# A change to a kernel

A Trainium2 kernel in Tile for eight cores. Each change is traced through the code before it is run; then its result is given, and at the end why.

## The inputs

From the reference program:

~~~python
D_MODEL = 1024
BATCH = 1
SEQ = 1024
DEPTH = 1
CHUNK = 64
D_MIX = D_MODEL
GDN_HEADS = 4
GDN_HEAD_DIM = 128
GDN_WIDTH = GDN_HEADS * GDN_HEAD_DIM
SC_WIDTH = D_MIX - GDN_WIDTH
SC_GROUPS = 8
GDN_CONV = 4
SC_CONV = 3
D_FF = -(-8 * D_MODEL // (3 * 256)) * 256
RMS_EPS = 1e-6
L2_EPS = 1e-6
Q_OFF = 0
K_OFF = GDN_WIDTH
V_OFF = 2 * GDN_WIDTH
Z_OFF = 3 * GDN_WIDTH
A_OFF = 4 * GDN_WIDTH
BETA_OFF = A_OFF + GDN_HEADS
SCB_OFF = BETA_OFF + GDN_HEADS
SCC_OFF = SCB_OFF + SC_WIDTH
SCH_OFF = SCC_OFF + SC_WIDTH
D_IN = SCH_OFF + SC_WIDTH
kernel_name = "hybrid_gdn_shortconv_adaln_block"
_drawn_inputs = setup_float32
def setup_float32(seed: int = 0) -> dict:
    key = jax.random.key(0)
    ks = jax.random.split(key, 20)
    f32 = jnp.float32
    nrm = lambda k, shape, scale: jax.random.normal(k, shape, f32) * scale
    dt = jnp.exp(jax.random.uniform(ks[8], (DEPTH, GDN_HEADS), f32, math.log(1e-3), math.log(1e-1)))
    return {
        "x": nrm(ks[0], (BATCH, SEQ, D_MODEL), 1.0),
        "c": nrm(ks[1], (BATCH, D_MODEL), 1.0),
        "w_ada": nrm(ks[2], (DEPTH, D_MODEL, 6 * D_MODEL), 0.5 * D_MODEL ** -0.5),
        "b_ada": nrm(ks[3], (DEPTH, 6 * D_MODEL), 0.02),
        "norm1_w": 1.0 + nrm(ks[4], (DEPTH, D_MODEL), 0.02),
        "w_in": nrm(ks[5], (DEPTH, D_MODEL, D_IN), D_MODEL ** -0.5),
        "conv_qkv_w": nrm(ks[6], (DEPTH, GDN_CONV, 3 * GDN_WIDTH), GDN_CONV ** -0.5),
        "A_log": jnp.log(jax.random.uniform(ks[7], (DEPTH, GDN_HEADS), f32, 1.0, 16.0)),
        "dt_bias": dt + jnp.log(-jnp.expm1(-dt)),
        "gdn_norm_w": 1.0 + nrm(ks[9], (DEPTH, GDN_HEAD_DIM), 0.02),
        "conv_short_w": nrm(ks[10], (DEPTH, SC_CONV, SC_WIDTH), SC_CONV ** -0.5),
        "w_out": nrm(ks[11], (DEPTH, D_MIX, D_MODEL), D_MIX ** -0.5),
        "norm2_w": 1.0 + nrm(ks[12], (DEPTH, D_MODEL), 0.02),
        "w_gate": nrm(ks[13], (DEPTH, D_MODEL, D_FF), D_MODEL ** -0.5),
        "w_up": nrm(ks[14], (DEPTH, D_MODEL, D_FF), D_MODEL ** -0.5),
        "w_down": nrm(ks[15], (DEPTH, D_FF, D_MODEL), D_FF ** -0.5),
        "norm_f_w": 1.0 + nrm(ks[16], (D_MODEL,), 0.02),
    }
def setup_float32(seed=0):
    import zlib
    import numpy as np
    out = dict(_drawn_inputs(seed))
    spreads = {}
    factors = {'norm1_w': 5.691, 'gdn_norm_w': 64.0, 'norm2_w': 53.549, 'norm_f_w': 8.744}
    for name, (base, spread) in spreads.items():
        noise = np.random.default_rng([zlib.crc32(name.encode()), seed]).standard_normal(out[name].shape)
        drawn = base * np.exp(spread * noise) if base else spread * noise
        out[name] = __import__('jax').numpy.asarray(drawn.astype(out[name].dtype))
    for name, factor in factors.items():
        out[name] = (out[name] * factor).astype(out[name].dtype)
    return out
def setup_inputs():
    return {k: jnp.asarray(v).astype(jnp.bfloat16) for k, v in setup_float32(0).items()}
~~~

## The kernel

This version passes the check below.

~~~python
import numpy as np
import ml_dtypes
import concourse.bass as bass
from concourse import mybir
ACT = mybir.ActivationFunctionType
ALU = mybir.AluOpType
AX = mybir.AxisListType
BF = mybir.dt.bfloat16
F32 = mybir.dt.float32
P = 128
LEVELS = (1, 2, 4, 8, 16, 32, 64)
def input_shard_spec():
    eight = ("core_a", "core_b", "hbm")
    return {"w_ada": (None, eight, None), "c": (None, eight)}
def _constants():
    i = np.arange(P)
    r, c = i[:, None], i[None, :]
    upper = (r <= c).astype(np.float32)
    mats = [
        (r == c).astype(np.float32),
        upper,
        -upper,
        np.where(c >= r, 0.0, -1e30),
        np.where(r > c, 0.0, -1e30),
    ]
    for s in LEVELS:
        same = (r // (2 * s)) == (c // (2 * s))
        mats.append((same & (r % (2 * s) >= s) & (c % (2 * s) < s)).astype(np.float32))
    return np.concatenate(mats, axis=1).astype(ml_dtypes.bfloat16)
def kernel(tc, ins, outs):
    nc = tc.nc
    V, S, G, T = nc.vector, nc.scalar, nc.gpsimd, nc.tensor
    groups = [list(range(8))]
    with tc.sbuf_pool(name="sb", bufs=1) as sb, tc.sbuf_pool(name="wst", bufs=1) as wst, \
            tc.psum_pool(name="ps", bufs=1) as pp:
        def ps(shape, dt=F32):
            return pp.tile(shape, dt, name="g", tag="g", bufs=4)
        def bank(tag, shape, dt=F32):
            return pp.tile(shape, dt, name=tag, tag=tag, bufs=1)
        bulk = []
        def load(out, in_, after=None, depth=3):
            d = nc.sync.dma_start(out=out, in_=in_)
            for prev in ([bulk[-depth]] if len(bulk) >= depth else []) + ([after] if after is not None else []):
                tc.add_manual_dep(
                    d.ins, prev.ins.name,
                    mybir.DependencyInfo(mybir.DependencyClass.Sync, mybir.DependencyReason.DATA),
                    reason="bounded DMA queue",
                )
            bulk.append(d)
            return d
        S.preload_act_table_set("natural_log_exp_and_others")
        const_np = _constants()
        ncm = const_np.shape[1]
        cdram = nc.inline_tensor(const_np, name="cmats")
        cm = sb.tile([P, ncm], BF, name="cm")
        wa = wst.tile([P, 2048], BF, name="wa")
        nc.sync.dma_start(out=wa[:], in_=ins["w_ada"][0, :, 0:2048])
        ccol = sb.tile([P, 1], BF, name="ccol")
        S.dma_start(out=ccol[:], in_=ins["c"][0, :].rearrange("(p o) -> p o", o=1))
        S.dma_start(out=cm[:, 0:P], in_=cdram[:, 0:P])
        pid = nc.sync.partition_id()
        xt = sb.tile([P, 1024], BF, name="xt")
        nc.sync.dma_start(out=xt[:], in_=ins["x"][0, bass.ds(pid * P, P), :])
        xh = sb.tile([4, 1024], BF, name="xh")
        nc.sync.dma_start(out=xh[:], in_=ins["x"][0, bass.ds(((pid + 7) & 7) * P + 124, 4), :])
        par = sb.tile([P, P], BF, name="par")
        V.memset(par[:], 0.0)
        row = lambda ap: ap.rearrange("(r f) -> r f", f=P)
        S.dma_start(out=par[0:48, :], in_=row(ins["b_ada"][0]))
        S.dma_start(out=par[48:56, :], in_=row(ins["norm1_w"][0]))
        S.dma_start(out=par[64:112, :], in_=row(ins["conv_qkv_w"][0].rearrange("j n -> (j n)")))
        G.dma_start(out=par[56:64, :], in_=row(ins["norm2_w"][0]))
        G.dma_start(out=par[112:124, :], in_=row(ins["conv_short_w"][0].rearrange("j n -> (j n)")))
        G.dma_start(out=par[124:125, :], in_=ins["gdn_norm_w"][0:1, :])
        dta = sb.tile([P, 8], BF, name="dta")
        G.dma_start(out=dta[:, 0:4], in_=ins["dt_bias"][0:1, :].to_broadcast([P, 4]))
        G.dma_start(out=dta[:, 4:8], in_=ins["A_log"][0:1, :].to_broadcast([P, 4]))
        mask_dram = nc.inline_tensor(
            np.array([[0.0]] + [[1.0]] * 7, dtype=np.float32), name="hmask")
        hm = sb.tile([P, 1], F32, name="hm")
        nc.sync.dma_start(out=hm[:], in_=mask_dram[bass.ds(pid, 1), :].to_broadcast([P, 1]))
        win = ins["w_in"][0].rearrange("(k p) n -> p k n", p=P)
        wab = sb.tile([P, 8, 8], BF, name="wab")
        nc.sync.dma_start(out=wab[:], in_=win[:, :, 2048:2056])
        def wtile():
            return wst.tile([P, 8, 512], BF, name="win", tag="win", bufs=10)
        def load_win(c0, after=None):
            t = wtile()
            load(t[:, 0:4, :], win[:, 0:4, c0:c0 + 512], after)
            load(t[:, 4:8, :], win[:, 4:8, c0:c0 + 512], after)
            return t
        ones = sb.tile([P, P], BF, name="ones")
        V.memset(ones[:], 1.0)
        nones = sb.tile([P, P], BF, name="nones")
        V.memset(nones[:], -1.0)
        o128 = sb.tile([P, P], BF, name="o128")
        V.memset(o128[:], 1.0 / 128)
        o1024 = sb.tile([P, P], BF, name="o1024")
        V.memset(o1024[:], 1.0 / 1024)
        ceps = sb.tile([P, P], BF, name="ceps")
        V.memset(ceps[:], 2.0 ** -13)
        eps6 = sb.tile([P, 1], F32, name="eps6")
        V.memset(eps6[:], 1e-6)
        epsq = sb.tile([P, 1], F32, name="epsq")
        V.memset(epsq[:], 128e-12)
        mhalf = sb.tile([P, 4], F32, name="mhalf")
        V.memset(mhalf[:], -0.5)
        Q = sb.tile([P, 6, 2, 2, P], BF, name="Q", tag="big6")
        V.memset(Q[:], 0.0)
        Sl = sb.tile([P, 8, 64], BF, name="Sl")
        V.memset(Sl[:, 0, :], 0.0)
        def bc_h(m, n=4):
            return m.unsqueeze(1).to_broadcast([P, n, P])
        dump = bank("q1", [P, 4, P])
        def warm(n):
            for _ in range(n):
                T.matmul(dump[:], ones[:], bc_h(nones[:]), start=True, stop=True, skip_group_check=True)
        warm(7)
        ident = cm[:, 0:P]
        Um = cm[:, P:2 * P]
        nU = cm[:, 2 * P:3 * P]
        maskT = cm[:, 3 * P:4 * P]
        maskS = cm[:, 4 * P:5 * P]
        lvl = {s: cm[:, (5 + i) * P:(6 + i) * P] for i, s in enumerate(LEVELS)}
        ce = sb.tile([P, 1], F32, name="ce")
        S.activation(ce[:], ccol[:], ACT.Exp, scale=-1.0)
        V.tensor_scalar(ce[:], ce[:], 1.0, None, ALU.add)
        V.reciprocal(ce[:], ce[:])
        cact = sb.tile([P, 1], BF, name="cact")
        V.tensor_tensor(cact[:], ccol[:], ce[:], ALU.mult)
        def ada_send(pa, n, nm):
            st = sb.tile([P, n], F32, name=nm + "s")
            cp = V.tensor_copy(st[:], pa[:])
            al = sb.tile([P, 8, n], F32, name=nm + "a")
            with tc.collective(replica_groups=groups, shared_outs=[al[:]], sems=1) as cc:
                (rv,) = cc.sems
                inc = cc.remote_dma_broadcast_einops(al[:], st[:], remote_sem=rv, repeat="R p f -> S p R f")
                cc.wait_inc(rv, inc, acquire=[al[:]])
            return al, cp
        pa1 = ps([P, 16])
        for j in range(16):
            T.matmul(pa1[:, j:j + 1], wa[:, j * P:(j + 1) * P], cact[:], start=True, stop=True)
        al1, cp1 = ada_send(pa1, 16, "m1")
        w_k = load_win(512)
        load(cm[:, P:ncm], cdram[:, P:ncm], after=cp1)
        w_v = load_win(1024)
        w_q = load_win(0)
        wa2 = wtile()[:].rearrange("p k n -> p (k n)")
        load(wa2, ins["w_ada"][0, :, 2048:6144])
        w_z = load_win(1536)
        w_sc = load_win(2056 + 512)
        w_sh = load_win(2056 + 1024)
        w_sb = load_win(2056)
        nf = sb.tile([P, 1024], BF, name="nf")
        load(nf[:], ins["norm_f_w"].rearrange("(o n) -> o n", o=1).to_broadcast([P, 1024]))
        wo = [wtile(), wtile()]
        woutv = ins["w_out"][0].rearrange("(k p) n -> p k n", p=P)
        for hf in range(2):
            for kh in (1, 0):
                load(wo[hf][:, 4 * kh:4 * kh + 4, :], woutv[:, 4 * kh:4 * kh + 4, hf * 512:(hf + 1) * 512])
        scr = sb.tile([P, 1024], BF, name="scr")
        ssx = sb.tile([P, 2], F32, name="ssx")
        S.activation(scr[0:4, :], xh[:], ACT.Square, accum_out=ssx[0:4, 1:2])
        S.activation(scr[:], xt[:], ACT.Square, accum_out=ssx[:, 0:1])
        rsx = sb.tile([P, 2], F32, name="rsx")
        for i, n in ((1, 4), (0, P)):
            S.activation(rsx[0:n, i:i + 1], ssx[0:n, i:i + 1], ACT.Ln, scale=1.0 / 1024, bias=eps6[0:n])
            S.activation(rsx[0:n, i:i + 1], rsx[0:n, i:i + 1], ACT.Exp, scale=-0.5)
        nea = sb.tile([P, 4], F32, name="nea")
        S.activation(nea[:], dta[:, 4:8], ACT.Exp)
        pp_ = ps([P, P], BF)
        T.transpose(pp_[:], par[:], ident)
        parT = sb.tile([P, P], F32, name="parT")
        V.tensor_copy(parT[:], pp_[:])
        tap = sb.tile([P, 48], F32, name="tap")
        V.tensor_scalar(tap[:], parT[:, 64:112], 0.5, None, ALU.mult)
        warm(4)
        dgq = sb.tile([P, 3, 16, P], BF, name="dgq", tag="big12")
        dgs = sb.tile([P, 12, P], BF, name="dgs")
        def diag(gi, j, i, eng=V):
            c = j * 12 + gi * 4 + i
            if eng is S:
                S.activation(dgq[:, gi, j * 4 + i, :], ident, ACT.Copy, scale=tap[:, c:c + 1])
            else:
                eng.tensor_scalar(dgq[:, gi, j * 4 + i, :], ident, tap[:, c:c + 1], None, ALU.mult)
        xn = sb.tile([P, 1024], BF, name="xn", tag="n2")
        V.tensor_scalar(xh[:], xh[:], rsx[0:4, 1:2], None, ALU.mult)
        V.tensor_scalar(xn[:], xt[:], rsx[:, 0:1], None, ALU.mult)
        pt = [ps([P, 4, 132], BF) for _ in range(2)]
        for k in range(8):
            T.transpose(pt[k // 4][:, k % 4, 0:4], xh[:, k * P:(k + 1) * P], cm[0:4, 0:4])
        for k in range(8):
            T.transpose(pt[k // 4][:, k % 4, 4:132], xn[:, k * P:(k + 1) * P], ident)
        warm(5)
        for j in range(4):
            for i in range(4):
                diag(1, j, i)
        for j in range(4):
            for i in range(4):
                diag(2, j, i, G)
        mod1 = sb.tile([P, 16], F32, name="mod1")
        V.tensor_reduce(out=mod1[:], in_=al1[:].rearrange("p r f -> p f r"), op=ALU.add, axis=AX.X)
        V.tensor_tensor(mod1[:], mod1[:], parT[:, 0:16], ALU.add)
        G1 = sb.tile([P, 8], F32, name="G1")
        V.scalar_tensor_tensor(G1[:], mod1[:, 8:16], 1.0, parT[:, 48:56], ALU.add, ALU.mult)
        hT = sb.tile([P, 8, 132], BF, name="hT")
        for k in (0, 4, 1, 5, 2, 6, 3, 7):
            if k < 4:
                V.tensor_scalar(hT[:, k, :], pt[0][:, k, :], G1[:, k:k + 1], mod1[:, k:k + 1], ALU.mult, ALU.add)
            else:
                S.activation(hT[:, k, :], pt[1][:, k - 4, :], ACT.Identity, scale=G1[:, k:k + 1], bias=mod1[:, k:k + 1])
        V.tensor_scalar(hT[:, :, 0:4], hT[:, :, 0:4], hm[:], None, ALU.mult)
        KO = (0, 4, 1, 5, 2, 6, 3, 7)
        def run(gen):
            for _ in gen:
                pass
        def g_mm(dst, w, i, halo):
            for n, k in enumerate(KO):
                T.matmul(dst, w[:, k, i * P:(i + 1) * P], hT[:, k, 0 if halo else 4:132], start=n == 0, stop=n == 7)
                if n == 3:
                    yield
        def g_proj_halo(w, o):
            for pr in range(2):
                t = ps([P, 2, 132])
                for i in range(2):
                    yield from g_mm(t[:, i, :], w, 2 * pr + i, True)
                    if i == 0:
                        yield
                if pr == 0:
                    S.activation(o[:, 0:2, :], t[:], ACT.Copy)
                else:
                    V.tensor_copy(o[:, 2:4, :], t[:])
                yield
        def g_proj_plain(w, t):
            for i in range(4):
                yield from g_mm(t[:, i, :], w, i, False)
                yield
        def conv_mm(t, psb, gi, i, ti):
            for j in range(4):
                T.matmul(t[:, ti, :], dgq[:, gi, j * 4 + i, :], psb[:, i, 1 + j:129 + j], start=j == 0, stop=j == 3)
        tht = [sb.tile([P, 4, P], F32, name=f"tht{i}") for i in range(2)]
        nth = [0]
        def silu2(o, t, n, scale):
            th = tht[nth[0] % 2]
            nth[0] += 1
            S.activation(th[:, 0:n, :], t, ACT.Tanh, scale=scale)
            V.scalar_tensor_tensor(o, th[:, 0:n, :], 1.0, t, ALU.add, ALU.mult)
        def g_conv_silu(psb, gi, o):
            t = ps([P, 4, P])
            for i in range(4):
                conv_mm(t, psb, gi, i, i)
                yield
            silu2(o[:], t[:], 4, 1.0)
            yield
        pab = bank("q0", [P, 8])
        for n, k in enumerate(KO):
            T.matmul(pab[:], hT[:, k, 4:132], wab[:, k, :], start=n == 0, stop=n == 7)
        ga = sb.tile([P, 4], F32, name="ga")
        V.tensor_tensor(ga[:], pab[:, 0:4], dta[:, 0:4], ALU.add)
        be = sb.tile([P, 4], F32, name="be")
        gm = sb.tile([P, 4], F32, name="gm")
        V.scalar_tensor_tensor(gm[:], ga[:], -1.0, ga[:], ALU.mult, ALU.max)
        S.activation(be[:], pab[:, 4:8], ACT.Exp, scale=-1.0)
        S.activation(gm[:], gm[:], ACT.Exp, scale=-1.0)
        S.activation(gm[:], gm[:], ACT.Ln, bias=1.0)
        S.preload_act_table_set("exp_and_others")
        V.scalar_tensor_tensor(gm[:], ga[:], 0.0, gm[:], ALU.max, ALU.add)
        gf = sb.tile([P, 4], F32, name="gf")
        V.scalar_tensor_tensor(gf[:], gm[:], -1.0, nea[:], ALU.mult, ALU.mult)
        ghl = sb.tile([P, 2, 4], BF, name="ghl")
        V.tensor_copy(ghl[:, 0, :], gf[:])
        V.tensor_tensor(ghl[:, 1, :], gf[:], ghl[:, 0, :], ALU.subtract)
        gU = sb.tile([P, 2, 4, P], BF, name="gU")
        for i in range(2):
            V.tensor_tensor(gU[:, i], bc_h(Um), ghl[:, i, :].unsqueeze(2).to_broadcast([P, 4, P]), ALU.mult)
        pk = sb.tile([P, 4, 132], BF, name="pk")
        run(g_proj_halo(w_k, pk))
        V.tensor_scalar(be[:], be[:], 1.0, None, ALU.add)
        beta = sb.tile([P, 4], F32, name="beta")
        V.reciprocal(beta[:], be[:])
        nbeta = sb.tile([P, 4], F32, name="nbeta")
        V.tensor_scalar(nbeta[:], beta[:], -1.0, None, ALU.mult)
        gb = [ghl[:, i, :].unsqueeze(2).to_broadcast([P, 4, P]) for i in range(2)]
        E = sb.tile([P, 4, P], BF, name="E")
        ET = sb.tile([P, 4, P], BF, name="ET")
        egcb = sb.tile([P, 4, P], BF, name="egcb")
        egct = sb.tile([P, 4], F32, name="egct")
        eglc = sb.tile([P, 4], F32, name="eglc")
        kT = sb.tile([P, 4, P], BF, name="kT")
        ksq = sb.tile([P, 4, P], BF, name="ksq")
        tk = []
        pD = bank("i0", [P, 4, P])
        T.matmul(pD[:], Um, gb[0], start=True, stop=False)
        T.matmul(pD[:], Um, gb[1], start=False, stop=False)
        T.matmul(pD[:], nones[:], gU[:, 0], start=False, stop=False)
        T.matmul(pD[:], nones[:], gU[:, 1], start=False, stop=False)
        T.matmul(pD[:], ident, bc_h(maskS), start=False, stop=True)
        for g in range(2):
            t = ps([P, 2, P])
            for i in range(2):
                conv_mm(t, pk, 1, 2 * g + i, i)
            tk.append(t)
        for g in range(2):
            hs = slice(2 * g, 2 * g + 2)
            silu2(kT[:, hs, :], tk[g][:], 2, 1.0)
            G.tensor_tensor(ksq[:, hs, :], kT[:, hs, :], kT[:, hs, :], ALU.mult)
        S.activation(E[:], pD[:], ACT.Exp)
        pDT = bank("q0", [P, 4, P])
        T.matmul(pDT[:], nU, gb[0], start=True, stop=False)
        T.matmul(pDT[:], nU, gb[1], start=False, stop=False)
        T.matmul(pDT[:], ones[:], gU[:, 0], start=False, stop=False)
        T.matmul(pDT[:], ones[:], gU[:, 1], start=False, stop=False)
        T.matmul(pDT[:], ident, bc_h(maskT), start=False, stop=True)
        pgc = bank("q1", [P, 4])
        T.matmul(pgc[:], Um, ghl[:, 0, :], start=True, stop=False)
        T.matmul(pgc[:], Um, ghl[:, 1, :], start=False, stop=True)
        nar = sb.tile([P, 4], F32, name="nar")
        s1 = sb.tile([P, 4], F32, name="s1")
        rec = sb.tile([P, 4], F32, name="rec")
        X = sb.tile([P, 4, P], BF, name="X")
        Xm = sb.tile([P, 7, 4, P], BF, name="Xm", tag="act7")
        pG, pss = [], []
        for g in range(2):
            t = ps([P, 2, P])
            for hh in range(2):
                h = 2 * g + hh
                T.matmul(t[:, hh, :], kT[:, h, :], kT[:, h, :], start=True, stop=True)
            pG.append(t)
        for g in range(2):
            t = bank(f"i{1 - g}", [P, 2])
            for hh in range(2):
                h = 2 * g + hh
                T.matmul(t[:, hh:hh + 1], ksq[:, h, :], ones[:, 0:1], start=True, stop=True)
            pss.append(t)
        S.activation(ET[:], pDT[:], ACT.Exp)
        S.activation(egct[:], pgc[:], ACT.Exp)
        TW = [sb.tile([P, 2, 2, P], BF, name=f"TW{g}") for g in range(2)]
        for g in range(2):
            hs = slice(2 * g, 2 * g + 2)
            V.tensor_scalar(s1[:, hs], pss[g][:], 1e-6, None, ALU.add)
            V.reciprocal(rec[:, hs], s1[:, hs])
            V.tensor_tensor(nar[:, hs], rec[:, hs], nbeta[:, hs], ALU.mult)
            for hh in range(2):
                h = 2 * g + hh
                V.scalar_tensor_tensor(X[:, h, :], pG[g][:, hh, :], nar[:, h:h + 1], E[:, h, :], ALU.mult, ALU.mult)
            V.tensor_tensor(Xm[:, 0, hs], X[:, hs], bc_h(lvl[1], 2), ALU.mult)
            V.tensor_tensor(Xm[:, 1, hs], X[:, hs], bc_h(lvl[2], 2), ALU.mult)
            V.tensor_tensor(TW[g][:, 0], Xm[:, 0, hs], bc_h(ident, 2), ALU.add)
        fillers = []
        def F(n):
            while n > 0 and fillers:
                try:
                    next(fillers[0])
                    n -= 1
                except StopIteration:
                    fillers.pop(0)
        vT = sb.tile([P, 4, P], BF, name="vT")
        qT = sb.tile([P, 4, P], BF, name="qT")
        pv = sb.tile([P, 4, 132], BF, name="pv")
        pq = sb.tile([P, 4, 132], BF, name="pq")
        ktok = sb.tile([P, 4, P], BF, name="ktok")
        nkw = sb.tile([P, 4, P], BF, name="nkw")
        kd = sb.tile([P, 4, P], BF, name="kd")
        vv = sb.tile([P, 4, P], BF, name="vv")
        narE = sb.tile([P, 4], F32, name="narE")
        br = sb.tile([P, 4], F32, name="br")
        eglI = sb.tile([P, 4, P], BF, name="eglI")
        qsq = sb.tile([P, 4, P], BF, name="qsq")
        qd = sb.tile([P, 4, P], BF, name="qd")
        attn = sb.tile([P, 4, P], BF, name="attn")
        zs = sb.tile([P, 4, P], BF, name="zs")
        yT = sb.tile([P, 8, P], BF, name="yT")
        pc = sb.tile([P, 4, 132], BF, name="pc")
        uc = sb.tile([P, 4, 132], BF, name="uc")
        sbb = sb.tile([P, 4, P], BF, name="sbb")
        xT = sb.tile([P, 8, P], BF, name="xT")
        box = {}
        def f_ktok():
            ptk = ps([P, 4, P], BF)
            for h in range(4):
                T.transpose(ptk[:, h, :], kT[:, h, :], ident)
            S.activation(ktok[:], ptk[:], ACT.Copy)
            yield
            pR = ps([P, 4, P])
            T.matmul(pR[:], ones[:], gU[:, 0], start=True, stop=False)
            T.matmul(pR[:], ones[:], gU[:, 1], start=False, stop=True)
            S.activation(egcb[:], pR[:], ACT.Exp)
            S.activation(eglc[:], pR[:, :, P - 1], ACT.Exp)
            yield
        def f_vv():
            ptv = ps([P, 4, P], BF)
            for h in range(4):
                T.transpose(ptv[:, h, :], vT[:, h, :], ident)
            yield
            V.tensor_tensor(vv[:], ptv[:], br[:].unsqueeze(2).to_broadcast([P, 4, P]), ALU.mult)
            yield
        def f_diagq():
            for j in range(4):
                for i in range(4):
                    diag(0, j, i, V)
                yield
        def f_attn():
            S.activation(qsq[:], qT[:], ACT.Square, scale=1.024)
            V.tensor_tensor(qd[:], qT[:], egcb[:], ALU.mult)
            pKQ = ps([P, 4, P])
            for h in range(4):
                T.matmul(pKQ[:, h, :], kT[:, h, :], qT[:, h, :], start=True, stop=True)
            V.tensor_tensor(attn[:], pKQ[:], ET[:], ALU.mult)
            yield
        def f_ada2():
            pa2 = ps([P, 32])
            for j in range(32):
                T.matmul(pa2[:, j:j + 1], wa2[:, j * P:(j + 1) * P], cact[:], start=True, stop=True)
                if j % 8 == 7:
                    yield
            box["al2"], _ = ada_send(pa2, 32, "m2")
            yield
        def f_z():
            t = ps([P, 4, P])
            yield from g_proj_plain(w_z, t)
            silu2(zs[:], t[:], 4, 0.5)
            V.tensor_scalar(zs[:], zs[:], parT[:, 124:125], 0.5, ALU.mult, ALU.mult)
            yield
        def f_sh():
            for pr in range(2):
                t = ps([P, 2, 132])
                for i in range(2):
                    yield from g_mm(t[:, i, :], w_sh, 2 * pr + i, True)
                    if i == 0:
                        yield
                V.tensor_tensor(uc[:, 2 * pr:2 * pr + 2, :], t[:], pc[:, 2 * pr:2 * pr + 2, :], ALU.mult)
                yield
        def f_sb():
            t = ps([P, 4, P])
            yield from g_proj_plain(w_sb, t)
            S.activation(sbb[:], t[:], ACT.Copy)
            yield
        def f_scconv():
            t = ps([P, 4, P])
            for i in range(4):
                for j in range(3):
                    T.matmul(t[:, i, :], dgs[:, j * 4 + i, :], uc[:, i, 2 + j:130 + j], start=j == 0, stop=j == 2)
                yield
            V.tensor_tensor(yT[:, 4:8, :], t[:], sbb[:], ALU.mult)
            yield
        def f_xT():
            px = ps([P, 8, P], BF)
            for k in range(8):
                T.transpose(px[:, k, :], xt[:, k * P:(k + 1) * P], ident)
                if k % 4 == 3:
                    yield
            S.activation(xT[:], px[:], ACT.Copy)
            yield
        fillers += [g_proj_halo(w_v, pv), g_conv_silu(pv, 2, vT), f_vv(), f_diagq(),
                    g_proj_halo(w_q, pq), g_conv_silu(pq, 0, qT), f_attn(), f_ada2()]
        for g in range(2):
            hs = slice(2 * g, 2 * g + 2)
            q0 = bank(f"q{g}", [P, 2, P])
            for hh in range(2):
                T.matmul(q0[:, hh, :], Xm[:, 0, 2 * g + hh, :], ident, start=True, stop=True)
            V.tensor_tensor(TW[g][:, 1], q0[:], bc_h(ident, 2), ALU.add)
        run(f_ktok())
        for i in range(2, 7):
            G.tensor_tensor(Xm[:, i], X[:], bc_h(lvl[LEVELS[i]]), ALU.mult)
        G.tensor_tensor(br[:], s1[:], mhalf[:], ALU.pow)
        G.tensor_tensor(br[:], br[:], beta[:], ALU.mult)
        G.tensor_tensor(narE[:], nar[:], egct[:], ALU.mult)
        G.tensor_tensor(nkw[:], ktok[:], narE[:].unsqueeze(2).to_broadcast([P, 4, P]), ALU.mult)
        G.tensor_tensor(kd[:], ktok[:], ET[:, :, P - 1:P].to_broadcast([P, 4, P]), ALU.mult)
        G.tensor_tensor(eglI[:], bc_h(ident), eglc[:].unsqueeze(2).to_broadcast([P, 4, P]), ALU.mult)
        qb = [bank(f"q{g}", [P, 128]) for g in range(2)]
        ib = [bank(f"i{g}", [P, 256]) for g in range(2)]
        F(2)
        for li in range(1, 7):
            s = LEVELS[li]
            nb = 64 // s
            half = lambda ap, b: ap.rearrange("p (b t i) -> p b t i", t=2, i=s)[:, :, b, :]
            for g in range(2):
                qp = qb[g][:].rearrange("p (h b i) -> p h b i", h=2, i=s)
                for hh in range(2):
                    T.matmul(qp[:, hh], Xm[:, li, 2 * g + hh, :], half(TW[g][:, 1, hh, :], 1), start=True, stop=True)
                qall = Q[:, li - 1, g].rearrange("p h c -> p (h c)")
                S.activation(half(qall, 1), qb[g][:].rearrange("p (b i) -> p b i", i=s), ACT.Copy)
            F(2)
            for g in range(2):
                tw = TW[g]
                qs = Q[:, li - 1, g]
                tp = ib[g][:].rearrange("p (t h b i) -> p t h b i", t=2, h=2, i=s)
                if li < 6:
                    for hh in range(2):
                        T.matmul(tp[:, 1, hh], tw[:, 0, hh, :], half(qs[:, hh, :], 1), start=True, stop=True)
                for hh in range(2):
                    T.matmul(tp[:, 0, hh], qs[:, hh, :], half(tw[:, 0, hh, :], 0), start=True, stop=True)
                for t in ((1, 0) if li < 6 else (0,)):
                    dst = half(tw[:, t].rearrange("p h c -> p (h c)"), t)
                    src = ib[g][:, 128 * t:128 + 128 * t].rearrange("p (b i) -> p b i", i=s)
                    V.tensor_tensor(dst, dst, src, ALU.add)
            F(2)
        Pk = sb.tile([P, 4, P], BF, name="Pk")
        for g in range(2):
            t = bank(f"q{g}", [P, 2, P])
            for hh in range(2):
                T.matmul(t[:, hh, :], TW[g][:, 0, hh, :], kd[:, 2 * g + hh, :], start=True, stop=True)
            if g == 0:
                V.tensor_copy(Pk[:, 0:2, :], t[:])
            else:
                S.activation(Pk[:, 2:4, :], t[:], ACT.Copy)
        ABs = sb.tile([P, 4, 2, 192], BF, name="ABs")
        pab_ = [[ps([P, 2, 192]) for e in range(2)] for g in range(2)]
        for g in range(2):
            for e in range(2):
                for hh in range(2):
                    T.matmul(pab_[g][e][:, hh, 0:P], ident, eglI[:, 2 * g + hh, :], start=hh == 0, stop=False, skip_group_check=True)
        for g in range(2):
            for e in range(2):
                for hh in range(2):
                    h = 2 * g + hh
                    T.matmul(pab_[g][e][:, hh, 0:P], nkw[:, h, :], Pk[:, h, :], start=False, stop=False, skip_group_check=True)
                    T.matmul(pab_[g][e][:, hh, P:192], Pk[:, h, :], vv[:, h, 64 * e:64 * e + 64], start=False, stop=hh == 1, skip_group_check=True)
            V.tensor_copy(ABs[:, 2 * g:2 * g + 2, 0, :], pab_[g][0][:])
            S.activation(ABs[:, 2 * g:2 * g + 2, 1, :], pab_[g][1][:], ACT.Copy)
        rx = sb.tile([P, 8, 192], BF, name="rx")
        def a2a(dst, src):
            with tc.collective(replica_groups=groups, shared_outs=[dst], sems=1) as cc:
                (rv,) = cc.sems
                inc = cc.remote_dma_broadcast_einops(dst, src, remote_sem=rv, rearrange="R P S F -> S P R F")
                cc.wait_inc(rv, inc, acquire=[dst])
        a2a(rx[:], ABs[:].rearrange("p h e f -> p (h e) f"))
        for j in range(12):
            G.tensor_scalar(dgs[:, j, :], ident, parT[:, 112 + j:113 + j], None, ALU.mult)
        fillers += [f_z(), g_proj_halo(w_sc, pc), f_sh(), f_sb(), f_scconv()]
        F(1000)
        PA = sb.tile([P, 4, P], BF, name="PA")
        tpa = ps([P, 4, P])
        for h in range(4):
            T.matmul(tpa[:, h, :], TW[h // 2][:, 0, h % 2, :], attn[:, h, :], start=True, stop=True)
        S.activation(PA[:], tpa[:], ACT.Copy)
        run(f_xT())
        oA = sb.tile([P, 4, P], BF, name="oA")
        pOA = ps([P, 4, P])
        for h in range(4):
            T.matmul(pOA[:, h, :], ident, qd[:, h, :], start=True, stop=False)
            T.matmul(pOA[:, h, :], nkw[:, h, :], PA[:, h, :], start=False, stop=True)
        V.tensor_copy(oA[:], pOA[:])
        pO = [bank(f"q{g}", [P, 2, P]) for g in range(2)]
        for g in range(2):
            for hh in range(2):
                T.matmul(pO[g][:, hh, :], vv[:, 2 * g + hh, :], PA[:, 2 * g + hh, :], start=hh == 0, stop=False, skip_group_check=True)
        pW = [bank("i1", [P, 4, P]), ps([P, 4, P])]
        def f_wo():
            for m in range(8):
                for k in range(4, 8):
                    T.matmul(pW[m // 4][:, m % 4, :], wo[m // 4][:, k, (m % 4) * P:(m % 4 + 1) * P], yT[:, k, :],
                             start=(m % 4 == 0 and k == 4), stop=False, skip_group_check=True)
                yield
        fillers.append(f_wo())
        S.preload_act_table_set("natural_log_exp_and_others")
        pS = bank("i0", [P, 64])
        V.tensor_copy(Sl[:, 1, :], rx[:, 0, P:192])
        for j in range(1, 7):
            T.matmul(pS[:], rx[:, j, 0:P], Sl[:, j, :], start=True, stop=True)
            V.tensor_tensor(Sl[:, j + 1, :], pS[:], rx[:, j, P:192], ALU.add)
            F(1)
        Sx = sb.tile([P, 8, 64], BF, name="Sx")
        a2a(Sx[:], Sl[:])
        F(1000)
        Sxh = Sx[:].rearrange("p (h e) c -> p h (e c)", e=2)
        al2 = box["al2"]
        mod2 = sb.tile([P, 32], F32, name="mod2")
        V.tensor_reduce(out=mod2[:], in_=al2[:].rearrange("p r f -> p f r"), op=ALU.add, axis=AX.X)
        V.tensor_tensor(mod2[:], mod2[:], parT[:, 16:48], ALU.add)
        G2 = sb.tile([P, 8], F32, name="G2")
        V.scalar_tensor_tensor(G2[:], mod2[:, 16:24], 1.0, parT[:, 56:64], ALU.add, ALU.mult)
        identf = sb.tile([P, P], F32, name="identf")
        V.tensor_copy(identf[:], ident)
        sqo = sb.tile([P, 4, P], BF, name="sqo")
        rso = sb.tile([P, 4, P], F32, name="rso")
        zr = sb.tile([P, 4, P], BF, name="zr")
        for g in range(2):
            hs = slice(2 * g, 2 * g + 2)
            for hh in range(2):
                T.matmul(pO[g][:, hh, :], Sxh[:, 2 * g + hh, :], oA[:, 2 * g + hh, :], start=False, stop=hh == 1, skip_group_check=True)
            S.activation(sqo[:, hs, :], pO[g][:], ACT.Square)
        for g in range(2):
            hs = slice(2 * g, 2 * g + 2)
            pn = ps([P, 2, P])
            T.matmul(pn[:], ceps[:], qsq[:, hs, :], start=True, stop=False)
            T.matmul(pn[:], o128[:], sqo[:, hs, :], start=False, stop=True)
            S.activation(rso[:, hs, :], pn[:], ACT.Ln, bias=epsq[:])
            S.activation(zr[:, hs, :], rso[:, hs, :], ACT.Exp, scale=-0.5)
            V.tensor_tensor(zr[:, hs, :], zr[:, hs, :], zs[:, hs, :], ALU.mult)
            V.tensor_tensor(yT[:, hs, :], pO[g][:], zr[:, hs, :], ALU.mult)
        x1T = sb.tile([P, 8, P], F32, name="x1T", tag="big6")
        sq2 = sb.tile([P, 8, P], BF, name="sq2")
        pn2 = ps([P, P])
        for hf in range(2):
            for k in range(4):
                for m in range(4 * hf, 4 * hf + 4):
                    T.matmul(pW[hf][:, m % 4, :], wo[hf][:, k, (m % 4) * P:(m % 4 + 1) * P], yT[:, k, :],
                             start=False, stop=(m % 4 == 3 and k == 3), skip_group_check=True)
        for m in range(8):
            V.scalar_tensor_tensor(x1T[:, m, :], pW[m // 4][:, m % 4, :], mod2[:, m:m + 1], xT[:, m, :], ALU.mult, ALU.add)
            S.activation(sq2[:, m, :], x1T[:, m, :], ACT.Square)
            T.matmul(pn2[:], o1024[:], sq2[:, m, :], start=m == 0, stop=m == 7)
        rs2 = sb.tile([P, P], F32, name="rs2")
        S.activation(rs2[:], pn2[:], ACT.Ln, bias=eps6[:])
        S.activation(rs2[:], rs2[:], ACT.Exp, scale=-0.5)
        xh2 = sb.tile([P, 8, P], BF, name="xh2", tag="n2")
        h2T = sb.tile([P, 8, P], BF, name="h2T")
        for q in range(2):
            V.tensor_tensor(xh2[:, 4 * q:4 * q + 4, :], x1T[:, 4 * q:4 * q + 4, :], bc_h(rs2[:]), ALU.mult)
        for m in range(8):
            if m < 4:
                S.activation(h2T[:, m, :], xh2[:, m, :], ACT.Identity, scale=G2[:, m:m + 1], bias=mod2[:, 8 + m:9 + m])
            else:
                V.tensor_scalar(h2T[:, m, :], xh2[:, m, :], G2[:, m:m + 1], mod2[:, 8 + m:9 + m], ALU.mult, ALU.add)
        S.preload_act_table_set("silu_and_others")
        wgv = ins["w_gate"][0].rearrange("(k p) n -> p k n", p=P)
        wuv = ins["w_up"][0].rearrange("(k p) n -> p k n", p=P)
        wdv = ins["w_down"][0].rearrange("(f p) n -> p f n", p=P)
        fgs = [(f, min(4, 22 - f)) for f in range(0, 22, 4)]
        wds, wgu = [], []
        for f0, n in fgs:
            c = slice(f0 * P, (f0 + n) * P)
            gu = []
            for wv in (wgv, wuv):
                wt = wtile()
                load(wt[:, 0:4, 0:n * P], wv[:, 0:4, c])
                load(wt[:, 4:8, 0:n * P], wv[:, 4:8, c])
                gu.append(wt)
            wgu.append(gu)
            wd = wtile()
            wdt = wd[:].rearrange("p k n -> p (k n)").rearrange("p (f n) -> p f n", n=1024)
            load(wdt[:, 0:n, :], wdv[:, f0:f0 + n, :])
            wds.append(wdt)
        act = sb.tile([P, 22, P], BF, name="act", tag="act7")
        sg = [sb.tile([P, 4, P], BF, name=f"sg{i}") for i in range(2)]
        pdn = [bank("i0", [P, 512]), bank("q0", [P, 512])]
        f3 = sb.tile([P, 3, 1024], F32, name="f3", tag="big12")
        x1t, g2b, x2 = f3[:, 0, :], f3[:, 1, :], f3[:, 2, :]
        def down(gi):
            f0, n = fgs[gi]
            for nn in range(2):
                for i in range(n):
                    f = f0 + i
                    T.matmul(pdn[nn][:], act[:, f, :], wds[gi][:, i, nn * 512:(nn + 1) * 512],
                             start=f == 0, stop=f == 21, skip_group_check=True)
        def token_major(q, which):
            t = bank("q1", [P, 512])
            for i in range(4):
                m = 4 * q + i
                src = x1T[:, m, :] if which == 0 else mod2[:, 24 + m:25 + m].to_broadcast([P, P])
                T.transpose(t[:, i * P:(i + 1) * P], src, identf[:])
            V.tensor_copy((x1t, g2b)[which][:, q * 512:(q + 1) * 512], t[:])
        for gi, (f0, n) in enumerate(fgs):
            pg = ps([P, 4, P])
            for i in range(n):
                for k in range(8):
                    T.matmul(pg[:, i, :], wgu[gi][0][:, k, i * P:(i + 1) * P], h2T[:, k, :], start=k == 0, stop=k == 7)
            pu = ps([P, 4, P])
            for i in range(n):
                for k in range(8):
                    T.matmul(pu[:, i, :], wgu[gi][1][:, k, i * P:(i + 1) * P], h2T[:, k, :], start=k == 0, stop=k == 7)
            s_ = sg[gi % 2]
            S.activation(s_[:, 0:n, :], pg[:, 0:n, :], ACT.Silu)
            V.tensor_tensor(act[:, f0:f0 + n, :], pu[:, 0:n, :], s_[:, 0:n, :], ALU.mult)
            if 1 <= gi <= 4:
                token_major((gi - 1) % 2, (gi - 1) // 2)
            if gi > 0:
                down(gi - 1)
        S.preload_act_table_set("natural_log_exp_and_others")
        down(len(fgs) - 1)
        ssf = sb.tile([P, 2], F32, name="ssf")
        rsf = sb.tile([P, 1], F32, name="rsf")
        for q in range(2):
            sl = slice(q * 512, (q + 1) * 512)
            V.tensor_tensor(x2[:, sl], pdn[q][:], g2b[:, sl], ALU.mult)
            V.tensor_tensor(x2[:, sl], x2[:, sl], x1t[:, sl], ALU.add)
            S.activation(scr[:, sl], x2[:, sl], ACT.Square, accum_out=ssf[:, q:q + 1])
        V.tensor_tensor(rsf[:], ssf[:, 0:1], ssf[:, 1:2], ALU.add)
        S.activation(rsf[:], rsf[:], ACT.Ln, scale=1.0 / 1024, bias=eps6[:])
        S.activation(rsf[:], rsf[:], ACT.Exp, scale=-0.5)
        of = sb.tile([P, 1024], BF, name="of")
        V.scalar_tensor_tensor(of[:], x2, rsf[:], nf[:], ALU.mult, ALU.mult)
        oall = sb.tile([P, 8, 1024], BF, name="oall")
        with tc.collective(replica_groups=groups, shared_outs=[oall[:]], sems=1) as cc:
            (rv,) = cc.sems
            inc = cc.remote_dma_broadcast_einops(oall[:], of[:], remote_sem=rv, repeat="R p f -> S p R f")
            cc.wait_inc(rv, inc, acquire=[oall[:]])
        nc.sync.dma_start(out=outs[0].rearrange("b (r p) f -> p (b r) f", p=P), in_=oall[:])
~~~

## The check

Each version is built for the chip and then run in the instruction-level simulator with its race detector on. The run must end, and the outputs must be finite and agree with the reference within bounds. A version can fail by a data race, a semaphore race, a deadlock, NaN or inf, wrong values, a read of memory that it has not written, or a refusal by the build. The simulator fills memory that was never written with NaN and refuses most reads of bytes that still belong to an earlier tile. Tile gives a tile its slot at its first write; tiles of one tag take their slots in the order in which the code first writes them, while other ready work may be reordered; a deadlock over slots is found when the kernel is built.

## Change 1, to the kernel above

~~~diff
--- before.py
+++ after.py
@@ -28,6 +28,10 @@
         mats.append((same & (r % (2 * s) >= s) & (c % (2 * s) < s)).astype(np.float32))
     return np.concatenate(mats, axis=1).astype(ml_dtypes.bfloat16)
 def kernel(tc, ins, outs):
+    E_ = mybir.EngineType
+    with tc.manual_schedule(engines={E_.PE, E_.Activation, E_.DVE, E_.Pool}):
+        _body(tc, ins, outs)
+def _body(tc, ins, outs):
     nc = tc.nc
     V, S, G, T = nc.vector, nc.scalar, nc.gpsimd, nc.tensor
     groups = [list(range(8))]
@@ -192,7 +196,7 @@
         for k in range(8):
             T.transpose(pt[k // 4][:, k % 4, 4:132], xn[:, k * P:(k + 1) * P], ident)
         warm(5)
-        for j in range(4):
+        for j in range(2):
             for i in range(4):
                 diag(1, j, i)
         for j in range(4):
@@ -262,6 +266,8 @@
         V.scalar_tensor_tensor(gm[:], ga[:], -1.0, ga[:], ALU.mult, ALU.max)
         S.activation(be[:], pab[:, 4:8], ACT.Exp, scale=-1.0)
         S.activation(gm[:], gm[:], ACT.Exp, scale=-1.0)
+        for i in range(4):
+            diag(1, 2, i)
         S.activation(gm[:], gm[:], ACT.Ln, bias=1.0)
         S.preload_act_table_set("exp_and_others")
         V.scalar_tensor_tensor(gm[:], ga[:], 0.0, gm[:], ALU.max, ALU.add)
@@ -273,6 +279,8 @@
         gU = sb.tile([P, 2, 4, P], BF, name="gU")
         for i in range(2):
             V.tensor_tensor(gU[:, i], bc_h(Um), ghl[:, i, :].unsqueeze(2).to_broadcast([P, 4, P]), ALU.mult)
+        for i in range(4):
+            diag(1, 3, i)
         pk = sb.tile([P, 4, 132], BF, name="pk")
         run(g_proj_halo(w_k, pk))
         V.tensor_scalar(be[:], be[:], 1.0, None, ALU.add)
@@ -303,7 +311,7 @@
         for g in range(2):
             hs = slice(2 * g, 2 * g + 2)
             silu2(kT[:, hs, :], tk[g][:], 2, 1.0)
-            G.tensor_tensor(ksq[:, hs, :], kT[:, hs, :], kT[:, hs, :], ALU.mult)
+            V.tensor_tensor(ksq[:, hs, :], kT[:, hs, :], kT[:, hs, :], ALU.mult)
         S.activation(E[:], pD[:], ACT.Exp)
         pDT = bank("q0", [P, 4, P])
         T.matmul(pDT[:], nU, gb[0], start=True, stop=False)
@@ -436,6 +444,8 @@
             S.activation(sbb[:], t[:], ACT.Copy)
             yield
         def f_scconv():
+            for j in range(12):
+                V.tensor_scalar(dgs[:, j, :], ident, parT[:, 112 + j:113 + j], None, ALU.mult)
             t = ps([P, 4, P])
             for i in range(4):
                 for j in range(3):
@@ -526,8 +536,6 @@
                 inc = cc.remote_dma_broadcast_einops(dst, src, remote_sem=rv, rearrange="R P S F -> S P R F")
                 cc.wait_inc(rv, inc, acquire=[dst])
         a2a(rx[:], ABs[:].rearrange("p h e f -> p (h e) f"))
-        for j in range(12):
-            G.tensor_scalar(dgs[:, j, :], ident, parT[:, 112 + j:113 + j], None, ALU.mult)
         fillers += [f_z(), g_proj_halo(w_sc, pc), f_sh(), f_sb(), f_scconv()]
         F(1000)
         PA = sb.tile([P, 4, P], BF, name="PA")
@@ -536,6 +544,8 @@
             T.matmul(tpa[:, h, :], TW[h // 2][:, 0, h % 2, :], attn[:, h, :], start=True, stop=True)
         S.activation(PA[:], tpa[:], ACT.Copy)
         run(f_xT())
+        identf = sb.tile([P, P], F32, name="identf")
+        V.tensor_copy(identf[:], ident)
         oA = sb.tile([P, 4, P], BF, name="oA")
         pOA = ps([P, 4, P])
         for h in range(4):
@@ -571,8 +581,6 @@
         V.tensor_tensor(mod2[:], mod2[:], parT[:, 16:48], ALU.add)
         G2 = sb.tile([P, 8], F32, name="G2")
         V.scalar_tensor_tensor(G2[:], mod2[:, 16:24], 1.0, parT[:, 56:64], ALU.add, ALU.mult)
-        identf = sb.tile([P, P], F32, name="identf")
-        V.tensor_copy(identf[:], ident)
         sqo = sb.tile([P, 4, P], BF, name="sqo")
         rso = sb.tile([P, 4, P], F32, name="rso")
         zr = sb.tile([P, 4, P], BF, name="zr")
~~~

### Trace

1. The diff, hunk by hunk.
   - `kernel` becomes a wrapper: the old body is now `_body(tc, ins, outs)`, run inside `tc.manual_schedule(engines={E_.PE, E_.Activation, E_.DVE, E_.Pool})`. It touches the instruction order of four engines; SP is not listed.
   - `diag(1, j, i)` after `warm(5)` runs for j = 0, 1 instead of 0..3; it writes `dgq[:, 1, 0..7]`.
   - `diag(1, 2, i)` is placed after the second `gm` activation; it writes `dgq[:, 1, 8..11]` on V.
   - `diag(1, 3, i)` is placed after the `gU` loop; it writes `dgq[:, 1, 12..15]` on V.
   - The `ksq` multiply moves from G to V.
   - The twelve `dgs` writes move from G, after the first `a2a`, to V at the head of `f_scconv`.
   - `identf` is created and copied after `run(f_xT())` instead of after `G2`.

2. `diag` moves. The reader is `conv_mm(t, pk, 1, 2 * g + i, i)`, which takes `dgq[:, 1, j * 4 + i, :]` for j = 0..3. Indices 0..7 are written after `warm(5)`, 8..11 among the gate arithmetic, 12..15 after `gU`, and all three precede the `tk` loop in the code. `tap` column c = j*12 + 4 + i reaches 3*12+4+3 = 43 of 48. `tap` and `ident` are written earlier. All 16 blocks are covered once.

3. `ksq` on V: both inputs are the same bf16 SBUF slice `kT[:, hs, :]`, and the output is bf16 in SBUF, so operands start in one quadrant. `silu2` writes `kT[:, hs]` on V just before, and Tile places the wait for that read after write. Its reader is the `pss` matmul, later in the code. This is legal.

4. `dgs` and `identf`. `f_scconv` writes `dgs[:, 0..11, :]` from `parT[:, 112..123]` before its first matmul reads `dgs[:, j * 4 + i, :]` (0..11). The only reader is that generator. `identf` is first read in `token_major`, far later, under the same name. Neither new place reads something unwritten.

5. The wrapper. A manual schedule over PE, ACT, DVE and Pool keeps each of those engines in the order in which the code emits. The printed lines do not include the builder's implementation of it; the name and the engine set are taken as meaning that. The question becomes whether the emitted order, with no reordering, lets every PSUM slot be freed before the next first write needs it. `ps` uses one tag, `g`, with `bufs=4`.

6. Tag `g` in first-write order, up to the fillers:
   - pa1 (1), pp_ (2), pt (3, 4), the two K halo tiles (5, 6), tk (7, 8), pG (9, 10), ptk (11), pR (12).
   - Tile 5 needs pa1's slot, which `cp` has read. Tiles 7, 8 need pt, which the `hT` writes have read. Tiles 9, 10 need the K halo tiles, copied into `pk`. Tile 11 needs tk[0], read by `silu2`.
   - In each case the last reader is emitted earlier. Nothing blocks up to here.

7. Fillers: how many steps run before `pab_`? `F` subtracts one per yield, and `StopIteration` costs nothing.
   - `g_mm` yields once, at `n == 3`.
   - `g_proj_halo`, per `pr`: the yield in `g_mm` for i = 0, the `if i == 0` yield, the yield in `g_mm` for i = 1, and one after the copy. That is 4 per pair, 8 in all.
   - `g_conv_silu`: 4 + 1 = 5. `f_vv`: 2. `f_diagq`: 4, since its yield lies in the j loop.
   - Running totals: V halo 8, V conv 13, vv 15, diagq 19, Q halo 27.

   The calls are `F(2)` before the loop, then two `F(2)` per `li` for li = 1..6: 2 + 6*4 = 26. No other `F` stands before `pab_`; the `Pk` block has none.

8. State after 26 steps: 26 - 19 = 7 steps into `g_proj_halo(w_q, pq)`. Steps 1 to 4 finish `pr = 0`. Step 5 is `pr = 1`, i = 0, n = 3; step 6 ends i = 0; step 7 is i = 1, n = 3. The generator is therefore suspended inside `g_mm(t[:, 1, :], ...)` with four of its eight matmuls emitted. The other four, and `V.tensor_copy(o[:, 2:4, :], t[:])`, have not been emitted.

   Tiles in this stretch: V halo 13, 14; V conv 15; ptv 16; Q halo 17, 18. All but 18 have had their last read. Tile 18 is open.

9. What follows in the emitted order: `Pk` uses banks q0 and q1, not tag `g`. Then `pab_ = [[ps([P, 2, 192]) for e in range(2)] for g in range(2)]` makes four tiles of tag `g`. The first matmul loop, `T.matmul(pab_[g][e][:, hh, 0:P], ident, eglI...)`, first writes all four before any is read; the copies into `ABs` come in the next loop, after that g's `nkw` matmuls.

   Four slots are needed at once. Tile 18 holds one, so three are free: (0,0), (0,1) and (1,0) take them, and `pab_[1][1]` has none.

10. Can a slot come free before that write? Two kinds of release exist.
    - Tile 18 is released after its remaining matmuls and its copy. These are emitted by `F(1000)`, after `a2a(rx[:], ...)`, and the matmuls are on PE. With PE held in emitted order they stand behind the `pab_[1][1]` matmul.
    - `pab_[0][0]` and `pab_[0][1]` are released after the `ABs` copies for g = 0, and `pab_[1][0]` after its copy for g = 1. Those need the `nkw` and `vv` matmuls of the second loop, also behind that matmul on PE.

    Both releases wait for PE work behind the blocked instruction. This is a cycle on one engine.

11. Does the earlier version avoid this by reordering? There PE may take other ready work, so the last Q halo matmuls (operands `w_q` and `hT`) can pass the blocked `pab_` matmul, V copies, and the slot comes free. The wrapper removes just that freedom. The shift of `dgs`, `ksq` or `diag` does not alter the 26 steps, since `f_scconv` is queued later.

12. Remaining places, briefly. After `F(1000)` the generators finish; tpa, px, pOA and pW[1] follow, each slot's last reader emitted earlier, and pn, pn2, pg and pu rotate through the rest. Banks i0, i1, q0 and q1 are each read before their next tile in the code. SP is not pinned, and the ten `win` slots free as their matmuls pass. In `a2a` and `ada_send` the send is emitted before the wait on every core. No second fault shows.

13. Weighing: the moved operands and new neighbours hold. The decisive finding is the suspended Q halo tile: one of four `g` slots is open when four `pab_` tiles must be written, and PE order forbids finishing it first. This is certain on every run if the four engines keep emitted order, and a slot deadlock is found when the kernel is built. The remaining doubt is the unseen meaning of `manual_schedule`. The forecast is a deadlock.

Verdict before the run: it deadlocks (chance of passing: 6 in 100).

### Result

The version deadlocked.

~~~text
concourse.bass_interp.DeadlockException: Deadlock detected!
Tile win_1225 (needed by I-1226, InstDMACopy from kernel.py::46) is waiting for a slot of tag 'win' (without tag= or offset=, a tile's tag is its name) of pool 'wst' (bufs=10); all of that tag's slots are held by win_1219, win_1222, win_199, win_202, win_204, win_207, win_210, win_213, win_218, win_219.
Tile g_752 (needed by I-759, InstMatmult from kernel.py::523) is waiting for a slot of tag 'g' (without tag= or offset=, a tile's tag is its name) of pool 'ps' (bufs=4); all of that tag's slots are held by g_720, g_749, g_750, g_751.
If the tiles on a line above must be live at the same time, raise bufs= for their tag or give some of them another tag.
Core 0, ins I-760, InstMatmult from kernel.py::523 deadlocked waiting for instruction I-759, InstMatmult from kernel.py::523 to start in instruction I-760
Core 0, ins I-761, InstMatmult from kernel.py::528 deadlocked waiting for instruction I-760, InstMatmult from kernel.py::523 to start in instruction I-761
Core 0, ins I-762, InstMatmult from kernel.py::529 deadlocked waiting for instruction I-761, InstMatmult from kernel.py::528 to start in instruction I-762
Core 0, ins I-763, InstMatmult from kernel.py::528 deadlocked waiting for instruction I-761, InstMatmult from kernel.py::528 to start in instruction I-763
Core 0, ins I-763, InstMatmult from kernel.py::528 deadlocked waiting for instruction I-762, InstMatmult from kernel.py::529 to start in instruction I-763
Core 0, ins I-764, InstMatmult from kernel.py::529 deadlocked waiting for instruction I-761, InstMatmult from kernel.py::528 to start in instruction I-764
Core 0, ins I-764, InstMatmult from kernel.py::529 deadlocked waiting for instruction I-762, InstMatmult from kernel.py::529 to start in instruction I-764
Core 0, ins I-765, InstMatmult from kernel.py::528 deadlocked waiting for instruction I-764, InstMatmult from kernel.py::529 to start in instruction I-765
[cut]
~~~

## Trying a fix

Steps 7 to 10 found it: `g_752`, needed by I-759 at line 523, is `pab_[1][1]`; `g_749` to `g_751` are its siblings, `g_720` the open Q halo tile. The `win` line likely follows from PE stopping. One yield must finish that halo before `pab_`.

~~~diff
--- before.py
+++ after.py
@@ -507,4 +507,5 @@
                     V.tensor_tensor(dst, dst, src, ALU.add)
             F(2)
+        F(1)
         Pk = sb.tile([P, 4, P], BF, name="Pk")
         for g in range(2):
~~~

`F(1)` makes 27 steps, exactly the end of the Q halo: its last four matmuls and V copy are emitted before `pab_`, and no convolution tile is opened. All four `g` slots can then come free. The banks and the later `g` tiles have their last readers emitted before their successors. No bytes are added. What remains is a second fault that the build deadlock hid, such as a race in the pinned order; that seems unlikely. Chance of passing: 88 in 100.

The patched version passed the check.

The pass confirms that finishing the Q halo tile before the `pab_` burst removes the deadlock, and it shows no second fault; the patched version was not run on a chip. The patch cures the fault and keeps every edit of change 1. It gives up a little of the filler work behind `a2a(rx[:], ...)`: four Q matmuls and one copy now stand before `Pk`.

## Why change 1 failed

The deciding rule comes from code and message: a tag with `bufs=4` has no slot for a fifth live tile, and the wait for one never ends when every release waits for work that stands later on the blocked engine.

The same `pab_` line passes in the first kernel, where PE was not pinned and other ready work could go first; which instruction passed it is not printed.

On a chip. The build stops while the instructions are being ordered, so no program exists and nothing reaches a chip.

The trace in hindsight. The forecast was right. Steps 7 to 10 decided it, and both the message and the pass after one more filler step agree with their count.

Two details are false, and neither touches the forecast. Step 1 puts `diag(1, 2, i)` after the second `gm` activation, but the diff puts it after the first, `ACT.Exp`, and before the second, `ACT.Ln`. Step 12 says that each bank is read before its next tile, but `dump` in q1 is only written, by `warm`, and never read.

Step 5 rested on the unprinted meaning of `manual_schedule`; the wait of I-761 for I-760, which by the code writes a different tile, bears out that PE order was kept. Step 11, on how the earlier kernel escaped, stays an inference, since no printed run shows its PE order. Step 12's claim of no second fault is supported by the pass of the patched version, which keeps every other edit.

To carry over. When a change pins engines to emitted order in a kernel with interleaved generators, count the generator steps to each burst of allocations, and check that the tiles still open plus the burst's simultaneous first writes fit the tag's `bufs`, where a tile counts as open if its release waits for work emitted later on the pinned engine that writes the burst.
